# A change to a kernel

A Trainium2 kernel in raw Bass. Each change is traced through the code before it is run; then its result is given, and at the end why.

## The inputs

From the reference program:

~~~python
D_MODEL = 1024
BATCH = 1
SEQ = 512
DEPTH = 1
LRU_WIDTH = 512
LRU_BLOCKS = 8
LRU_BD = LRU_WIDTH // LRU_BLOCKS
LRU_C = 8.0
CONV_W = 4
DIFF_HEADS = 4
DIFF_HD = 64
DIFF_QBLK = 128
SWA_HEADS = 8
SWA_KV_HEADS = 2
SWA_GROUP = SWA_HEADS // SWA_KV_HEADS
SWA_HD = 64
WINDOW = 128
SWA_BLK = WINDOW
N_BRANCHES = 3
BRANCH_WIDTH = 512
REL_BUCKETS = 32
REL_MAX_DIST = 128
N_ATTN_HEADS = DIFF_HEADS + SWA_HEADS
N_EXPERTS = 32
TOP_K = 4
D_FF = 1024
SWIGLU_LIMIT = 7.0
SWIGLU_ALPHA = 1.702
MOE_BLK = 128
NORM_EPS = 1e-6
NEG_INF = -1e30
IN_SPLITS = (LRU_WIDTH, LRU_WIDTH,
             DIFF_HEADS * 2 * DIFF_HD, DIFF_HEADS * 2 * DIFF_HD, DIFF_HEADS * 2 * DIFF_HD,
             SWA_HEADS * SWA_HD, SWA_KV_HEADS * SWA_HD, SWA_KV_HEADS * SWA_HD,
             N_BRANCHES * D_MODEL)
IN_WIDTH = sum(IN_SPLITS)
DN_HEADS = 8
DN_HEAD_DIM = 64
DN_WIDTH = DN_HEADS * DN_HEAD_DIM
DN_CONV = 3
DN_CHUNK = 64
ATT_GROUPS = ((128, 1), (512, 4), (2048, 16))
N_GROUPS = 3
def setup_inputs(seed=0):
    out = dict(first_inputs(seed))
    for name, value in second_inputs(seed + 1).items():
        if name != "x":
            out[name + "_2"] = value
    return out
def setup_inputs(seed=0):
    import zlib
    import numpy as np
    out = dict(_drawn_inputs(seed))
    spreads = {}
    factors = {'norm_mix': 5.698,
     'norm_ffn': 2.866,
     'conv_b': 3.281,
     'lru_ba': 8.0,
     'lru_bx': 8.0,
     'diff_qnorm': 8.0,
     'diff_knorm': 8.0,
     'diff_lambda': 4.247,
     'diff_subln': 38.121,
     'swa_qnorm': 8.0,
     'swa_knorm': 8.0,
     'swa_sinks': 200.0,
     'b_router': 14.574,
     'b1': 8.0,
     'b2': 42.304,
     'dn_out_norm_w_2': 21.092,
     'attn_q_norm_w_2': 23.759,
     'attn_k_norm_w_2': 22.407,
     'norm2_w_2': 6.488}
    for name, (base, spread) in spreads.items():
        noise = np.random.default_rng([zlib.crc32(name.encode()), seed]).standard_normal(out[name].shape)
        drawn = base * np.exp(spread * noise) if base else spread * noise
        out[name] = jnp.asarray(drawn.astype(out[name].dtype))
    for name, factor in factors.items():
        out[name] = (out[name] * factor).astype(out[name].dtype)
    return out
~~~

## The kernel

This version passes the check below. Parts that the changes do not touch are left out, as marked.

~~~python
from contextlib import ExitStack, contextmanager
import math
import numpy as np
import concourse.bass as bass
from concourse import mybir
F32 = mybir.dt.float32
U32 = mybir.dt.uint32
I32 = mybir.dt.int32
F32R = mybir.dt.float32r
BF16 = mybir.dt.bfloat16
ACT = mybir.ActivationFunctionType
ALU = mybir.AluOpType
AX = mybir.AxisListType
P = 128
T = 512
TT = T // P
D = 1024
# ... lines 18 to 22 left out
HD = 64
E = 32
TOPK = 4
DFF = 1024
FFC = 2816 // P
# ... lines 28 to 120 left out
    for name, (_, n) in COLS.items():
# ... lines 122 to 134 left out
def product(nc, out, x, y, start, stop, gives=None):
    first = nc.tensor.matmul(out, x[0], y[0], start=start, stop=False)
    if gives is not None:
        first.then_inc(gives, 1)
    nc.tensor.matmul(out, x[1], y[0], start=False, stop=False)
    return nc.tensor.matmul(out, x[0], y[1], start=False, stop=stop)
class WeightRing:
    def __init__(self, nc, ctx):
        self.nc = nc
        self.buf, self.part = twin(nc, ctx, "weight_ring", [P, 12, UNIT_F])
        self.loaded = [ctx.enter_context(nc.semaphore(f"weights_loaded{s}")) for s in range(8)]
        self.used = ctx.enter_context(nc.semaphore("weights_used"))
# ... lines 147 to 150 left out
        self.taken = 0
        self.done = {"act": 0, "dve": 0}
        self.base = 0
# ... lines 154 to 156 left out
        self.base = self.issued = self.taken = self.done["act"] = self.done["dve"] = at
# ... lines 158 to 165 left out
    def size(self, t):
        dims = self.units[t][1]
        return dims[0] * dims[1]
    def view(self, where, slot, dims):
        return where[:, slot, 0:dims[0] * dims[1]].rearrange("p (a b) -> p a b", a=dims[0])
# ... lines 171 to 177 left out
    def load(self, sp, n):
        for _ in range(n):
# ... lines 180 to 182 left out
            source, dims = self.units[t]
# ... lines 184 to 186 left out
            view = self.view(self.buf, s, dims)
# ... lines 188 to 200 left out
    def ahead(self, who, eng, upto):
        end = len(self.units) if self.limit is None else self.limit
        while self.done[who] <= upto and self.done[who] < end:
            t = self.done[who]
            n = self.size(t)
            full, lo = self.buf[:, self.slot(t), 0:n], self.part[:, self.slot(t), 0:n]
            hi = self.part[:, self.hi_slot(t), 0:n]
            if who == "act":
                eng.wait_ge(self.loaded[self.slot(t)], self.landed(t))
                if t - self.base >= self.slots // 2:
                    eng.wait_ge(self.used, t - self.base - self.slots // 2 + 1)
                self.nc.scalar.activation(hi, full, ACT.Copy).then_inc(self.rounded, 1)
            else:
                eng.wait_ge(self.rounded, t - self.base + 1)
                self.nc.vector.tensor_tensor(lo, full, hi, ALU.subtract).then_inc(self.split, 1)
            self.done[who] += 1
    def take(self, pe):
        t = self.taken
        self.taken += 1
        pe.wait_ge(self.split, t - self.base + 1)
        dims = self.units[t][1]
        return self.view(self.part, self.hi_slot(t), dims), self.view(self.part, self.slot(t), dims)
def cols_of(w, k, c0, n=P):
    return w[0][:, k, c0:c0 + n], w[1][:, k, c0:c0 + n]
def build(nc, a, out):
    ctx = ExitStack()
    with ctx:
        dma_ok = ctx.enter_context(nc.allow_non_contiguous_dma(reason="weight tiles are strided"))
        ring = WeightRing(nc, ctx)
        def sb(stack, name, shape, dt=F32):
            return stack.enter_context(nc.sbuf_tensor(name, shape, dt))
        x_tok, x_part = twin(nc, ctx, "x_tok", [P, TT, D])
# ... lines 233 to 237 left out
        ps = ctx.enter_context(nc.psum_tensor("ps", [P, 8, 512], F32))
# ... lines 239 to 244 left out
        def col(name, j=0, n=1):
            base, _ = COLS[name]
            return cols[:, base + j:base + j + n]
        @contextmanager
        def stage(*names):
            with ExitStack() as s:
                sems = [s.enter_context(nc.semaphore(n)) for n in names]
                with nc.Block() as block:
                    yield [block] + sems
                nums = [x.num for x in sems]
                nc.all_engine_barrier(sems_to_clear=range(min(nums), max(nums) + 1))
# ... lines 256 to 260 left out
        ring.slots = 4
# ... lines 262 to 269 left out
        ring.add_pair(wide(w_in, 2560), DK, 512, by_rows=False)
# ... lines 271 to 323 left out
        with stage("c_loaded", "small_loaded", "const_loaded", *[f"x_loaded{t}" for t in range(TT)], *[f"tile_loaded{c}" for c in range(DK)],
# ... lines 325 to 329 left out
            def _(sp):
                sp.dma_start(c_raw, a["columns"][:, 0:DK]).then_inc(c_loaded, 16)
                for c in range(DK):
                    sp.dma_start(ring.buf[:, 4 + c, :], w_ada[P * c:P * c + P, 0:2048]).then_inc(tile_loaded[c], 16)
                    if c == 1:
                        sp.dma_start(cols[:, :], a["columns"]).then_inc(small_loaded, 16)
                for t in range(TT):
                    sp.dma_start(x_tok[:, t, :], a["x"][0, P * t:P * t + P, :]).then_inc(x_loaded[t], 16)
                sp.wait_ge(c_loaded, 16)
                sp.wait_ge(cond_ready, 1)
                ring.load(sp, 2)
# ... lines 341 to 359 left out
            def _(pe):
                pe.wait_ge(const_loaded, 16)
                for b in range(16):
                    pe.wait_ge(mod_summed, b // 8 + 1)
                    last = nc.tensor.matmul(ps[:, 0, b:b + 1], mod_sum[:, P * b:P * b + P], ones[:, 0:1], start=True, stop=True)
                last.then_inc(picked, 1)
            @block.vector
            def _(dve):
# ... lines 368 to 370 left out
                for c in range(1, DK):
# ... lines 372 to 375 left out
                    else:
                        for h in range(2):
                            part = slice(1024 * h, 1024 * h + 1024)
# ... lines 379 to 412 left out
        NORM = ["norm_summed", "norm_rooted", "norm_rows", "norm_turned", "norm_full", "norm_odd", "norm_hi", "norm_lo"]
        def norm_steps(sems, banks, scale, shift, full, hi, lo):
            summed, rooted, rows_ready, turned, full_ready, odd_ready, hi_ready, lo_ready = sems
# ... lines 416 to 467 left out
        def chan(buf, at_, n=BC, w=T):
# ... lines 469 to 495 left out
            def _(sp):
                sp.dma_start(lru_w[:, 0], a["lru_a"].rearrange("p (c j) -> p c j", c=BC)).then_inc(lru_loaded, 16)
                sp.dma_start(lru_w[:, 1], a["lru_x"].rearrange("p (c j) -> p c j", c=BC)).then_inc(lru_loaded, 16)
                sp.dma_start(onehot, a["bucket_onehot"]).then_inc(bias_loaded, 16)
                sp.dma_start(mask, a["bucket_mask"]).then_inc(bias_loaded, 16)
                sp.dma_start(rel_bias, a["rel_bias"]).then_inc(bias_loaded, 16)
                ring.load(sp, 2)
                sp.wait_ge(bias_summed, 1)
                sp.dma_start(bias_rows.ap(), rows).then_inc(bias_stored, 16)
                sp.wait_ge(bias_stored, 16)
                src = bass.AP(tensor=bias_rows.ap().tensor, offset=0, ap=[[1, P], [TOEP, 4], [1, 512]])
                sp.dma_start(shift_d, src).then_inc(shifted, 16)
                src = bass.AP(tensor=bias_rows.ap().tensor, offset=4 * TOEP + 256, ap=[[1, P], [TOEP, 8], [1, 256]])
                sp.dma_start(shift_s, src).then_inc(shifted, 16)
                ring.load(sp, 4)
                sp.wait_ge(lru_loaded, 32)
# ... lines 512 to 929 left out
        def stream(hT, elements, batches, units, order, sq, factors, v_turn, stats, s_buf, p_turned, sub=None, merge=None, side=None, lse_of=None, mods=None):
# ... lines 931 to 952 left out
            with stage("group_ready", "bank_free0", "bank_free1", "squared", "summed", "rooted", "factors_ready", "spread_ready",
# ... lines 954 to 997 left out
                    def _(pool):
                        for g, at in enumerate(mods["from"]):
                            if g:
                                pool.wait_ge(mod_added, DK * g)
                            if mods["after"][g]:
                                pool.wait_ge(mod_summed, mods["after"][g])
                            nc.gpsimd.memset(mods["sum"][g], 0.0)
                            pool.drain()
                            pool.dma_start(mods["sum"][g][0:1, :], a["b_ada"][0:1, at:at + 512]).then_inc(mod_started, 16)
                            for c in range(DK):
                                n = DK * g + c
                                if c and (mod_rooms[n] == mod_rooms[n - 1]):
                                    pool.wait_ge(mod_added, n)
                                elif c >= 2:
                                    pool.wait_ge(mod_added, n - 1)
                                pool.dma_start(mod_room(n), w_ada[P * c:P * c + P, at:at + 512]).then_inc(mod_loaded[mod_rooms[n]], 16)
# ... lines 1014 to 1314 left out
                def _(dve):
# ... lines 1316 to 1377 left out
                    def norm(i):
# ... lines 1379 to 1381 left out
                        total, recip = stats[:, 1, at:at + n], stats[:, 2, at:at + n]
# ... lines 1383 to 1403 left out
                    def gate(e):
# ... lines 1405 to 1583 left out
        stream(hT, elements, batches, units, order, scratch4, factors, v_turn, stats, s_buf, p_turned,
               mods={"from": (3072, 3584, 4096, 4608, 2048, 2560, 5120, 5632), "sum": [*g_ffn, *g_ffn, *g_mix, *g_ffn], "room": mod_tile[:, :],
                     "second": [g_mix[0]] * 4 + [g_mix[1], g_ffn[0], g_ffn[1], None], "after": (0, 0, 1, 2, 0, 3, 4, 0),
                     "cols": [mod_cols[:, 24 + 4 * g:28 + 4 * g] for g in range(4)] + [None] * 4},
               sub=dict(rows=[oT[:, 1, h, :] for h in range(4)], units=[4 * h + 3 for h in range(4)], wide=side_room[:, 7680:8192],
                        root=sub_root, gain=small[:, 40:41]),
               merge=dict(sources=[(oT[:, n], his[n], oT_part[:, n]) for n in range(3)], out=chan(xn_flat, 0, DK), branch=half_x(x_tok[:, :, :], 0), room_free=[("values_ready", 16)], gate_free=[("keys_scaled", 6)],
                          gate=work[:, 0:1024].rearrange("p (a b) -> p a b", a=2), gated=work[:, 1024:1536],
# ... lines 1592 to 1598 left out
                def _(sp):
                    ring.load(sp, 6 * NB)
# ... lines 1601 to 1626 left out
                def _(act):
                    def round_source(n):
                        full, hi, _ = sources[n]
                        nc.scalar.activation(hi, full, ACT.Copy).then_inc(source_rounded, 1)
                    round_source(0)
                    for p in range(2 * NB):
                        ring.ahead("act", act, first_unit + 3 * p + 1)
                        if p % 2 == 0 and p // 2 + 1 < NB:
                            round_source(p // 2 + 1)
                        for m in range(4):
                            i = 4 * p + m
                            ring.ahead("act", act, first_unit + 3 * p + 2 + m // 2)
                            act.wait_ge(gate_ready, i + 1)
                            if i >= 2:
                                act.wait_ge(merged, i - 1)
                            nc.scalar.activation(sig[:, i % 2, :], ps[:, m, :], ACT.Sigmoid).then_inc(sig_ready, 1)
# ... lines 1643 to 1663 left out
        def project_out(srcT, gate, load_x=None, more=()):
# ... lines 1665 to 1669 left out
                def _(sp):
                    if load_x is not None:
                        sp.dma_start(x_tok[:, :, :], load_x.rearrange("(t p) d -> p t d", p=P)).then_inc(x_loaded, 16)
                    for dst, src in more:
                        sp.dma_start(dst, src).then_inc(more_loaded, 16)
                    ring.load(sp, 4)
                    if more:
                        sp.wait_ge(more_loaded, 16 * len(more))
# ... lines 1678 to 1696 left out
                def _(act):
                    for k in range(DK):
                        nc.scalar.activation(hi[:, k, :], full[:, k, :], ACT.Copy).then_inc(rounded, 1)
                    for j in range(2):
                        ring.ahead("act", act, first_unit + 2 * j + 2)
                        for t in range(TT):
                            act.wait_ge(x_ready, 4 * j + t + 1)
                            nc.scalar.activation(ring.buf[:, 11 - 4 * j, 512 * t:512 * t + 512], x_tok[:, t, 512 * j:512 * j + 512], ACT.Square,
                                                 accum_out=small[:, 4 * j + t:4 * j + t + 1])
# ... lines 1706 to 1830 left out
                nc.tensor.matmul(ps[:, 1, 0:E * TT + E], K["before"], chosen[:, :, :].rearrange("p t e -> p (t e)"), start=True, stop=False)
# ... lines 1832 to 1971 left out
        y_stored = [ctx.enter_context(nc.semaphore(f"y_stored{n}")) for n in range(2)]
        def experts_pass(rounds, prefetched, sems, joined, routed=None):
# ... lines 1974 to 2036 left out
            def load_tile(sp, t, o, src, dims):
                rows = dims[0] // 2
                for part in range(2):
                    q, slot, half, _ = t.half(o + part)
                    if not (t.first and prefetched):
                        sp.wait_ge(used, q + (free0 - 7))
                    room = full_half((q, slot, half)).rearrange("p (a b) -> p a b", a=rows)
                    sp.dma_start(room, src[:, rows * part:rows * part + rows, :]).then_inc(loaded[2 * slot + half], 16)
# ... lines 2045 to 2118 left out
            def on_tensor(pe):
# ... lines 2120 to 2179 left out
                def turn(t):
# ... lines 2181 to 2188 left out
                    if not t.last:
                        pe.wait_ge(xg_ready, t.i + 2 if t.more else t.i + 1)
                        for s in range(2):
                            pe.wait_ge(hidden_ready, t.i * 2 + (s + 1))
# ... lines 2193 to 2195 left out
                with when_needed(pe):
                    if not prefetched:
                        nc.tensor.nop().then_inc(used, 8)
                    each_turn(pe, prologue, turn)
            def on_scalar(act):
                def round_half(t, o):
                    h = t.half(o)
                    act.wait_ge(loaded[2 * h[1] + h[2]], t.landed(o))
                    act.wait_ge(used, h[0] + (free0 - 3))
# ... lines 2205 to 2213 left out
                def read_out(t):
                    buf = 1 - t.parity
                    act.wait_ge(y_free, t.i)
                    act.wait_ge(used, t.half(3 if t.last else 11)[0] + (1 + free0))
                    nc.scalar.activation(y_out[:, buf, :], ps[:, 6:8, :].rearrange("p b n -> p (b n)"), ACT.Copy).then_inc(y_read, 1)
                def prologue(t):
# ... lines 2220 to 2223 left out
                    else:
                        act.nop().then_inc(w_rounded, 4)
# ... lines 2226 to 2228 left out
                def round_hidden(i):
                    for s in range(2):
                        act.wait_ge(turned, i * 2 + (s - 1))
                        nc.scalar.activation(hid_hi[:, 4 * s:4 * s + 4, :],
                                             ps[:, 4 + s, :].rearrange("p (c n) -> p c n", c=4), ACT.Copy).then_inc(hid_rounded, 1)
# ... lines 2234 to 2264 left out
            def clear_bias(act):
# ... lines 2266 to 2268 left out
                act.nop().then_inc(y_read, 1)
            def on_vector(dve):
                def split_half(t, o):
                    h = t.half(o)
                    dve.wait_ge(w_rounded, h[0] + 1)
                    nc.vector.tensor_tensor(lo_half(h), full_half(h), hi_half(h), ALU.subtract).then_inc(w_split, 1)
# ... lines 2275 to 2310 left out
                def split_hidden(i):
                    for s in range(2):
                        dve.wait_ge(hid_rounded, i * 2 + (s - 1))
                        nc.vector.tensor_tensor(hid_lo[:, 4 * s:4 * s + 4, :],
                                                ps[:, 4 + s, :].rearrange("p (c n) -> p c n", c=4),
                                                hid_hi[:, 4 * s:4 * s + 4, :], ALU.subtract).then_inc(hid_ready, 1)
                def turn(t):
                    if not t.first and not t.last:
                        split_hidden(t.i)
                    if not t.last:
# ... lines 2321 to 2329 left out
                        dve.wait_ge(used, t.half(7)[0] + (1 + free0))
                        for s in range(2):
                            pairs = ps[:, 2 * s:2 * s + 2, :].rearrange("p b (n two) -> p b n two", two=2)
                            half = slice(512 * s, 512 * s + 512)
# ... lines 2334 to 2341 left out
                        for s in range(2):
                            half = slice(512 * s, 512 * s + 512)
                            dve.wait_ge(act_ready, t.i * 2 + (s + 1))
                            nc.vector.scalar_tensor_tensor(lin[:, half], lin[:, half], 1.0, glu[:, half], ALU.add, ALU.mult)\
                                .then_inc(hidden_ready, 1)
# ... lines 2347 to 2351 left out
                        if not t.first:
                            for o in range(12, 16):
                                split_half(t, o)
                                if o == 13 and not t.more:
                                    split_hidden(t.i + 1)
# ... lines 2357 to 2361 left out
        rooms = lambda n: ring.buf[:, n:n + 2, :].rearrange("p s n -> p (s n)").rearrange("p (t d) -> p t d", t=TT)
# ... lines 2363 to 2367 left out
        pass_sems = ["hot_ready", "table_ready", "table_read", "x_turned", "xg_rounded", "xg_ready", "up_read",
                     "glu_ready", "act_ready", "hidden_ready", "turned", "hid_rounded", "hid_ready", "y_read", "y_free",
                     "b1_loaded", "b1_rounded", "b1_ready", "w_rounded", "w_split", "b2_summed", "b2_added", "halves_used"]
        first_tiles = ring.units[block2_at:block2_at + 2]
        route_sems = ["tables_loaded", "first_rounded", "hf_even", "hf_odd", "h_turned", "h_ready", "h_stored", "turned_logits", "logits_copied",
                      "logits_ready", "hot_made", "rows_made", "tops_ready", "exps_ready", "chosen_ready", "places_ready", "slots_ready", "table_made",
# ... lines 2374 to 2385 stand in the diff
            of_pass = experts_pass(0, True, sems[0:n + 8], joined, (tables_made, rows_cleared, h_ready, h_stored, parts_ready, in_pass))
            of_rounds = experts_pass(T // P - 1, False, sems[n + 8:2 * n + 16], joined)
            halves_used = sems[n - 1]
            @block.sync
            def _(sp):
# ... lines 2391 to 2393 left out
                rows_of = lambda j: y_rows[:, :].rearrange("(t p j) d -> j p t d", p=P, j=TOPK)[j]
                sp.wait_ge(y_stored[0], 16 * (E // 2 - 1))
                sp.wait_ge(y_stored[1], 16 * (E // 2 - 2))
# ... lines 2397 to 2415 stand in the diff
                of_pass[1](pool)
                of_rounds[1](pool)
            @block.tensor
            def _(pe):
                of_router[2](pe)
                of_pass[2](pe)
                of_rounds[2](pe)
            @block.scalar
            def _(act):
                of_router[3](act, of_pass[5])
                of_pass[3](act)
                of_rounds[3](act)
                def scale_rows(t):
# ... lines 2429 to 2435 stand in the diff
                    nc.scalar.activation(junk[:, t, :], x_tok[:, t, :], ACT.Square, accum_out=small[:, 8 + t:9 + t])
                    act.drain()
                    nc.scalar.activation(small[:, 12 + t:13 + t], small[:, 8 + t:9 + t], ACT.Sqrt, scale=1.0 / D, bias=col("eps")).then_inc(rooted, 1)
# ... lines 2439 to 2441 left out
            def _(dve):
# ... lines 2443 to 2445 left out
                def invert(t):
                    dve.wait_ge(rooted, t + 1)
                    nc.vector.reciprocal(small[:, 8 + t:9 + t], small[:, 12 + t:13 + t])
                    dve.drain().then_inc(inverted, 1)
                total, gate = xn_tok, gate_rows[:, 1, :]
                dve.wait_ge(first_rows, 16 * TT)
                for t in range(TT):
                    nc.vector.tensor_scalar(total[:, t, :], total[:, t, :], soft[:, t, 0:1], None, ALU.mult)
                for j, rows in ((1, second_rows), (2, third_rows)):
                    dve.wait_ge(rows, 16 * TT)
                    dve.drain()
# ... lines 2457 to 2472 stand in the diff
                    else:
                        nc.vector.scalar_tensor_tensor(total[:, t, :], last, weight, total[:, t, :], ALU.mult, ALU.add)
                        dve.drain()
                        nc.vector.tensor_tensor(total[:, t, :], total[:, t, :], gate, ALU.mult)
                        dve.drain()
# ... lines 2478 to 2483 stand in the diff
        ring.restart(block2_at)
        ring.limit = None
        experts.close()
        moe.close()
        first_block.close()
        arena, arena_part = (x[:, 8:12, :].rearrange("p s n -> p (s n)") for x in (ring.buf, ring.part))
        h1T_lo = in_ring(ring.part)
# ... lines 2491 to 2510 left out
        w_ab_lo = arena_part[:, 2048:2304].rearrange("p (k n) -> p k n", k=DK)
        w_ab_hi = arena_part[:, 2304:2560].rearrange("p (k n) -> p k n", k=DK)
# ... lines 2513 to 2520 left out
        first_unit = ring.taken
        x_mid = nc.dram_tensor("x_mid", (T, D), F32).ap()
        with stage(*NORM, "x_stored", "ab_loaded", "w_ab_rounded", "w_ab_ready", "abT_ready", "abT_read", "ab_ready", "ab_biased", "ab_exp", "g_ready", "cum_ready",
                   "cum_read", "group_ready", "convolved", "silued", "squared", "sums_ready", "norms_root", "norms_ready",
                   "turned", "turned_k", "turned_v", "gates_ready") as (
                block, *norm_sems, x_stored, ab_loaded, w_ab_rounded, w_ab_ready, abT_ready, abT_read, ab_ready, ab_biased, ab_exp, g_ready, cum_ready,
# ... lines 2527 to 2529 left out
            norm_lo = norm_sems[-1]
            norm_root, norm_factors, norm_rows, norm_turn, norm_to_hi, norm_to_lo = norm_steps(
                norm_sems, (2, 3, 4, 5), lambda k: col("norm1", k), None, None, *h1T)
            @block.sync
            def _(sp):
                for _ in range(2):
                    ring.landed_before(sp)
                sp.dma_start(x_mid.rearrange("(t p) d -> p t d", p=P), x_tok[:, :, :]).then_inc(x_stored, 16)
                sp.dma_start(w_ab, w_in2[:, 2048:2080].rearrange("(k p) n -> p k n", p=P)).then_inc(ab_loaded, 16)
                sp.dma_start(masks[:, :, :], a["joins"].rearrange("p (m i) -> p m i", i=HD)).then_inc(ab_loaded, 16)
                ring.load(sp, 8)
                sp.wait_ge(ab_loaded, 32)
                sp.wait_ge(x_stored, 16)
            @block.tensor
            def _(pe):
# ... lines 2545 to 2577 left out
                for n in range(2, 12):
                    if n % 2 == 0:
                        w = ring.take(pe)
                    if n >= 4:
                        pe.wait_ge(convolved, n - 3)
# ... lines 2583 to 2586 left out
                    if n == 11:
                        pe.wait_ge(group_ready, n + 1)
                        nc.tensor.nop().then_inc(ring.used, 1)
# ... lines 2590 to 2624 left out
            def _(act):
                act.nop().then_inc(ring.rounded, 1)
# ... lines 2627 to 2633 left out
                for n in range(12):
# ... lines 2635 to 2646 left out
                    if n == 6:
# ... lines 2648 to 2654 left out
                        act.drain().then_inc(gates_ready, 1)
                    act.wait_ge(convolved, n + 1)
# ... lines 2657 to 2743 left out
        joined, kbg = room[8:10], room[10:12]
# ... lines 2745 to 2759 left out
        with stage(*[f"{n}{d}" for n in per_unit for d in range(2)], "k_dec_ready", "ws_ready", "v_ready", "o_one_read", "updated", "o_two_ready",
# ... lines 2761 to 2781 left out
            def _(pe):
# ... lines 2783 to 2793 left out
                def step(d, m, t, k):
                    b0, b1 = 2 * d, 2 * d + 1
                    tok = lambda q: slice(P * t + HD * q, P * t + HD * q + HD)
# ... lines 2797 to 2997 left out
            def _(dve):
                def step(d, m, t, k):
                    b0, b1 = 2 * d, 2 * d + 1
                    e = qkT[m % 2][d]
                    if k == 0:
# ... lines 3003 to 3006 left out
                        nc.vector.tensor_tensor(e, ps[:, b0, :], joined[d], ALU.add).then_inc(rows_read[d], 1)
                    elif k == 1:
# ... lines 3009 to 3018 left out
                        nc.vector.tensor_tensor(heads(t_sb[d]), along(eye_c), heads(t_sb[d]), ALU.subtract).then_inc(t0_made[d], 1)
# ... lines 3020 to 3022 left out
                        nc.vector.tensor_tensor(heads(tT[d]), along(eye_c), heads(tT[d]), ALU.subtract).then_inc(tt_ready[d], 1)
                        if d == 0 and m == 0:
                            ring.ahead("dve", dve, z_unit + 1)
                    elif k in (5, 7, 9, 11, 13):
                        l = (k - 3) // 2
                        if l < 5:
                            dve.wait_ge(d_ready[d], 4 * m + l)
                            nc.vector.tensor_tensor(t_sb[d], t_sb[d], ps[:, b0, :], ALU.subtract).then_inc(t_ready[d], 1)
                        dve.wait_ge(dt_ready[d], 5 * m + l)
                        nc.vector.tensor_tensor(tT[d], tT[d], ps[:, b1, :], ALU.subtract).then_inc(tt_ready[d], 1)
                def turn(m, n, part):
                    i = 2 * m + n
                    pair = ps[:, 4:6, :].rearrange("p b (x c v) -> p x b c v", x=2, c=BC)
                    if part == 0:
                        dve.wait_ge(ws_ready, i + 1)
                        nc.vector.tensor_tensor(pairs(v_new), pairs(u_of[n]), pair[:, 0], ALU.subtract).then_inc(v_ready, 1)
# ... lines 3039 to 3071 left out
        with stage("squared", "sums_ready", "rooted", "rows_ready", "turned") as (
                block, squared, sums_ready, rooted, rows_ready, turned):
            @block.sync
            def _(sp):
                ring.load(sp, 2)
            @block.tensor
            def _(pe):
                for n, t in enumerate(tiles_in_order):
                    pe.wait_ge(rows_ready, n + 1)
                    for c in range(BC):
                        last = nc.tensor.transpose(ps[:, 4 + n, P * c:P * c + P], v_tok[:, t, P * c:P * c + P], ident)
                    last.then_inc(turned, 1)
            @block.scalar
            def _(act):
                for pair in tile_pairs:
                    nc.scalar.activation(v_tok[:, pair, :], dn_out[:, pair, :], ACT.Square).then_inc(squared, 1)
                act.wait_ge(sums_ready, 1)
                nc.scalar.activation(roots, sums, ACT.Sqrt, scale=1.0 / HD, bias=col("eps")).then_inc(rooted, 1)
                ring.ahead("act", act, first_unit)
                for n, t in enumerate(tiles_in_order):
                    act.wait_ge(turned, n + 1)
                    act.wait_ge(rows_ready, TT)
                    nc.scalar.activation(dn_out[:, :, P * t:P * t + P], ps[:, 4 + n, :].rearrange("p (c n) -> p c n", c=BC), ACT.Copy)
            @block.vector
            def _(dve):
# ... lines 3097 to 3105 left out
                dve.wait_ge(rooted, 1)
# ... lines 3107 to 3110 left out
                for t in tiles_in_order:
                    nc.vector.tensor_tensor(v_tok[:, t, :].rearrange("p (h v) -> p h v", h=8), z[:, t, :].rearrange("p (h v) -> p h v", h=8),
                                            roots[:, t, :].unsqueeze(2).to_broadcast([P, 8, HD]), ALU.mult).then_inc(rows_ready, 1)
# ... lines 3114 to 3134 left out
        for g in range(3):
# ... lines 3136 to 3148 left out
            for c in range(BC):
# ... lines 3150 to 3152 left out
                rows = [slice(HD * p, HD * p + HD) for p in range(2)]
# ... lines 3154 to 3178 left out
        hi_b = arena_part[:, 0:2048].rearrange("p (c t) -> p c t", c=BC)
        order = lay_out(elements, batches, units, out_after=("evict", 23), after=[[], [("w_sum",)]], lse=True)
        stream(h1T, elements, batches, units, order, squares2, factors2, v_turn2, stats2, s_buf2, p_turned2,
               merge=dict(sources=[(dn_out[:, :, :], half_x(x_part[:, :, :], 0), dn_out_part[:, :, :]), (o_bT, hi_b, o_g_part[:, 0])],
                          out=chan(xn_flat, 0, DK), branch=half_x(x_tok[:, :, :], 1), early=v_room, room_free=[], gate_free=[], gate=arena[:, 6656:7680].rearrange("p (a b) -> p a b", a=2), gated=arena[:, 7680:8192], after=[[], [("weights_read", 13)]]),
               side=side, lse_of=dict(sums=stats2[:, 1, :], lse=lse, turned=lse_t, most=lse_m, selector=selector, out=o_g,
                           parts=parts_room[:, 0:3 * T].rearrange("h (g t) -> h g t", g=3), selector_parts=parts_room[:, 3 * T:4 * T]))
        project_out((chan(xn_flat, 0, DK), h1T_hi, as_chunks(xn_part[:, :, :])), None, load_x=x_mid)
        att.close()
        ffn = ctx.enter_context(ExitStack())
        actT, actT_lo = twin(nc, ffn, "ffn_hidden", [P, FFC, T])
# ... lines 3190 to 3203 stand in the diff
                norm_turn(pe, 1)
                w = ring.take(pe)
                for k in range(DK):
                    if k + 2 < DK:
                        norm_turn(pe, k + 2)
                    pe.wait_ge(norm_lo, k + 1)
                    for m in range(2):
                        last = product(nc, ps[:, m, :], cols_of(w, k, P * m), (h1T_hi[:, k, :], h1T_lo[:, k, :]), k == 0, k == DK - 1)
                        if k == DK - 1:
                            last.then_inc(up_ready, 1)
                for j in range(1, FFC):
                    w = ring.take(pe)
                    for m in range(2):
                        n = 2 * j + m
                        if n >= 8:
                            pe.wait_ge(raw_ready, n - 7)
                        for k in range(DK):
# ... lines 3221 to 3230 stand in the diff
                norm_root(act, True)
                for k in range(DK):
                    norm_to_hi(act, k)
                act.wait_ge(pads_ready, 1)
                for j in range(FFC):
                    ring.ahead("act", act, first_up + j + 1)
                    for m in range(2):
                        n = 2 * j + m
                        act.wait_ge(up_ready, n + 1)
                        if j >= 4:
                            act.wait_ge(convolved, n - 7)
# ... lines 3242 to 3253 stand in the diff
                    norm_to_lo(dve, k)
                nc.vector.memset(raw2[:, :, :, 0:1], 0.0)
                nc.vector.memset(raw2[:, :, :, T + 1:T + 2], 0.0)
# ... lines 3257 to 3262 stand in the diff
                        dve.wait_ge(raw_ready, 2 * j + m + 1)
                        nc.vector.tensor_scalar(dst, src[:, 0:T], col("ffn_conv", 3 * f), None, ALU.mult)
                        for k in range(1, 3):
                            dve.drain()
                            last = nc.vector.scalar_tensor_tensor(dst, src[:, k:k + T], col("ffn_conv", 3 * f + k), dst, ALU.mult, ALU.add)
                        last.then_inc(convolved, 1)
                    if j >= 1:
# ... lines 3270 to 3320 stand in the diff
              ("x", "b_ada", "w_ada", "w_in", "w_branch", "w_out", "w_router", "w1", "b1", "w2", "b2", "rel_bias", "w_in_2",
               "w_dn_out_2", "w_attn_out_2", "w_o_2", "w_ffn_up_2", "w_ffn_down_2")}
    c = constants()
# ... lines 3324 to 3351 left out
~~~

## The check

Each version is built for the chip and then run in the instruction-level simulator with its race detector on. The run must end, and the outputs must be finite and agree with the reference within bounds. A version can fail by a data race, a semaphore race, a deadlock, NaN or inf, wrong values, a read of memory that it has not written, or a refusal by the build. The simulator fills memory that was never written with NaN and refuses most reads of bytes that still belong to an earlier tile.

## Change 1, to the kernel above

~~~diff
--- before.py
+++ after.py
@@ -2374,12 +2374,12 @@
                       "weights_ready", "weights_turned", "tables_made", "rows_cleared", "bias_made", "parts_rounded", "parts_ready"]
         with stage(*pass_sems, *[f"tiles_loaded{n}" for n in range(8)], *[f"late_{n}" for n in pass_sems], *[f"late_tiles_loaded{n}" for n in range(8)],
                    *NORM, *route_sems, "joined", "first_rows", "second_rows", "third_rows", *[f"last_rows{t}" for t in range(TT)], "x_ready", "tiles_loaded",
-                   "unit_rounded", "rooted", "inverted") as (
+                   "next_loaded", "unit_rounded", "rooted", "inverted") as (
                 block, *sems):
             n = len(pass_sems)
             of_route = 2 * n + 16 + len(NORM)
             routing = sems[of_route:of_route + len(route_sems)]
-            joined, first_rows, second_rows, third_rows, *last_rows, x_ready, tiles_loaded, unit_rounded, rooted, inverted = \
+            joined, first_rows, second_rows, third_rows, *last_rows, x_ready, tiles_loaded, next_loaded, unit_rounded, rooted, inverted = \
                 sems[of_route + len(route_sems):]
             of_router, in_pass = route(sems[2 * n + 16:of_route], *routing)
             tables_made, rows_cleared, h_ready, h_stored, parts_ready = (routing[route_sems.index(n)] for n in ("tables_made", "rows_cleared", "h_ready", "h_stored", "parts_ready"))
@@ -2397,19 +2397,22 @@
                 def load_rows(j, landed):
                     for t in range(TT):
                         sp.dma_start(y_of[j][t], rows_of(j)[:, t, :]).then_inc(landed, 16)
+                def load_tile(u):
+                    tile, dims = first_tiles[u]
+                    sp.dma_start(ring.view(ring.buf, u, dims), tile).then_inc(next_loaded if u else tiles_loaded, 16)
                 load_rows(0, first_rows)
                 sp.wait_ge(halves_used, 12 * E - 4)
                 sp.wait_ge(y_stored[1], 16 * (E // 2 - 1))
+                sp.wait_ge(y_stored[0], 16 * (E // 2))
                 load_rows(1, second_rows)
-                sp.wait_ge(y_stored[0], 16 * (E // 2))
                 load_rows(2, third_rows)
-                for u, (tile, dims) in enumerate(first_tiles):
-                    sp.dma_start(ring.view(ring.buf, u, dims), tile).then_inc(tiles_loaded, 16)
+                load_tile(0)
                 sp.wait_ge(halves_used, 12 * E)
                 sp.wait_ge(y_stored[1], 16 * (E // 2))
                 for t in range(TT):
                     sp.dma_start(y_of[3][t], rows_of(3)[:, t, :]).then_inc(last_rows[t], 16)
-                sp.wait_ge(tiles_loaded, 32)
+                load_tile(1)
+                sp.wait_ge(next_loaded, 16)
             @block.gpsimd
             def _(pool):
                 of_router[1](pool)
@@ -2429,7 +2432,7 @@
                     act.wait_ge(inverted, t + 1)
                     nc.scalar.activation(xn_tok[:, t, :], x_tok[:, t, :], ACT.Identity, scale=small[:, 8 + t:9 + t], bias=0.0)
                 act.wait_ge(halves_used, 12 * E)
-                act.wait_ge(tiles_loaded, 32)
+                act.wait_ge(tiles_loaded, 16)
                 nc.scalar.activation(ring.part[:, 4, :], ring.buf[:, 0, :], ACT.Copy).then_inc(unit_rounded, 1)
                 for t in range(TT):
                     act.wait_ge(x_ready, t + 1)
@@ -2457,16 +2460,13 @@
                     for t in range(TT):
                         nc.vector.scalar_tensor_tensor(total[:, t, :], y_of[j][t], soft[:, t, j:j + 1], total[:, t, :], ALU.mult, ALU.add)
                 dve.drain()
-                for t in range(2):
-                    nc.vector.tensor_tensor(total[:, t, :], total[:, t, :], gate, ALU.mult)
-                    dve.drain()
-                    nc.vector.tensor_tensor(total[:, t, :], total[:, t, :], x_tok[:, t, :], ALU.add)
-                dve.wait_ge(unit_rounded, 1)
-                nc.vector.tensor_tensor(ring.part[:, 0, :], ring.buf[:, 0, :], ring.part[:, 4, :], ALU.subtract)
+                nc.vector.tensor_tensor(total[:, 0, :], total[:, 0, :], gate, ALU.mult)
+                dve.drain()
+                nc.vector.tensor_tensor(total[:, 0, :], total[:, 0, :], x_tok[:, 0, :], ALU.add)
                 for t in range(TT):
                     last, weight = y_of[3][t], soft[:, t, 3:4]
                     dve.wait_ge(last_rows[t], 16)
-                    if t < 2:
+                    if t == 0:
                         nc.vector.scalar_tensor_tensor(last, last, weight, gate, ALU.mult, ALU.mult)
                         dve.drain()
                         nc.vector.tensor_tensor(x_tok[:, t, :], total[:, t, :], last, ALU.add).then_inc(x_ready, 1)
@@ -2478,6 +2478,8 @@
                         nc.vector.tensor_tensor(x_tok[:, t, :], x_tok[:, t, :], total[:, t, :], ALU.add).then_inc(x_ready, 1)
                     if t:
                         invert(t - 1)
+                dve.wait_ge(unit_rounded, 1)
+                nc.vector.tensor_tensor(ring.part[:, 0, :], ring.buf[:, 0, :], ring.part[:, 4, :], ALU.subtract)
                 invert(TT - 1)
                 nc.vector.tensor_scalar(xn_tok[:, TT - 1, :], x_tok[:, TT - 1, :], small[:, 7 + TT:8 + TT], None, ALU.mult)
         reset_ring()
@@ -3190,14 +3192,25 @@
         raw2 = arena[:, 0:4 * 2 * (T + 2)].rearrange("p (b m t) -> p b m t", b=4, m=2)
         conv2 = xn_flat.rearrange("p (b m t) -> p b m t", b=4, m=2)
         first_up = ring.taken
-        with stage(*NORM, "pads_ready", "up_ready", "raw_ready", "convolved", "gates_ready", "hidden_ready") as (
-                block, *norm_sems, pads_ready, up_ready, raw_ready, convolved, gates_ready, hidden_ready):
+        first_down = first_up + FFC
+        ND = FFC // 2
+        AHEAD = 3
+        hid_hi2 = arena_part[:, 4 * 2 * (T + 2):4 * 2 * (T + 2) + AHEAD * 2 * T].rearrange("p (b k t) -> p b k t", b=AHEAD, k=2)
+        with stage(*NORM, "pads_ready", "up_ready", "raw_ready", "convolved", "gates_ready", "hidden_ready",
+                   "hid_rounded", "hid_split", "down_ready", "rows_ready", "stored") as (
+                block, *norm_sems, pads_ready, up_ready, raw_ready, convolved, gates_ready, hidden_ready,
+                hid_rounded, hid_split, down_ready, rows_ready, stored):
+            down_bank = lambda t, h: (2 * t + 4) % 8 + h
             norm_lo = norm_sems[-1]
             norm_root, norm_factors, norm_rows, norm_turn, norm_to_hi, norm_to_lo = norm_steps(
                 norm_sems, (4, 5, 6, 7), lambda k: col("norm2", k), None, None, *h1T)
             @block.sync
             def _(sp):
-                ring.load(sp, FFC)
+                ring.load(sp, FFC + ND)
+                for t in range(TT):
+                    sp.wait_ge(rows_ready, t + 1)
+                    sp.dma_start(out[0, P * t:P * t + P, :], x_tok[:, t, :]).then_inc(stored, 16)
+                sp.wait_ge(stored, 16 * TT)
             @block.tensor
             def _(pe):
                 norm_turn(pe, 0)
@@ -3221,10 +3234,27 @@
                             last = product(nc, ps[:, n % 8, :], cols_of(w, k, P * m), (h1T_hi[:, k, :], h1T_lo[:, k, :]), k == 0, k == DK - 1,
                                            ring.used if j and m == k == 0 else None)
                         last.then_inc(up_ready, 1)
-                pe.wait_ge(up_ready, 2 * FFC)
-                nc.tensor.nop().then_inc(ring.used, 1)
+                for j in range(ND):
+                    w = ring.take(pe)
+                    pe.wait_ge(hid_split, j + 1)
+                    for t in range(TT):
+                        if j == 0:
+                            pe.wait_ge(raw_ready, 2 * FFC - 6 + 2 * t)
+                        for h in range(2):
+                            for k in range(2):
+                                tok = slice(P * t, P * t + P)
+                                last = product(nc, ps[:, down_bank(t, h), :], (hid_hi2[:, j % AHEAD, k, tok], actT_lo[:, 2 * j + k, tok]),
+                                               cols_of(w, k, 512 * h, 512), j == 0 and k == 0, j == ND - 1 and k == 1,
+                                               ring.used if t == h == k == 0 else None)
+                        if j == ND - 1:
+                            last.then_inc(down_ready, 1)
             @block.scalar
             def _(act):
+                def round_hidden(j):
+                    act.wait_ge(hidden_ready, 2 * j + 2)
+                    if j >= AHEAD:
+                        act.wait_ge(ring.used, first_down - ring.base + j - AHEAD + 1)
+                    nc.scalar.activation(hid_hi2[:, j % AHEAD], actT[:, 2 * j:2 * j + 2, :], ACT.Copy).then_inc(hid_rounded, 1)
                 def silu(j):
                     act.wait_ge(convolved, 2 * j + 1)
                     nc.scalar.activation(conv2[:, j % 4, 0, :], conv2[:, j % 4, 0, :], ACT.Silu).then_inc(gates_ready, 1)
@@ -3242,12 +3272,22 @@
                         nc.scalar.activation(raw2[:, j % 4, m, 1:1 + T], ps[:, n % 8, :], ACT.Copy).then_inc(raw_ready, 1)
                     if j >= 1:
                         silu(j - 1)
+                    if j >= FFC - 4 and j < FFC - 4 + AHEAD:
+                        round_hidden(j - (FFC - 4))
                 silu(FFC - 1)
+                for j in range(ND):
+                    ring.ahead("act", act, first_down + j + 1)
+                    if j + AHEAD < ND:
+                        round_hidden(j + AHEAD)
             @block.vector
             def _(dve):
                 def hidden(j):
                     dve.wait_ge(gates_ready, j + 1)
-                    nc.vector.tensor_tensor(actT[:, j, :], conv2[:, j % 4, 0, :], conv2[:, j % 4, 1, :], ALU.mult)
+                    nc.vector.tensor_tensor(actT[:, j, :], conv2[:, j % 4, 0, :], conv2[:, j % 4, 1, :], ALU.mult).then_inc(hidden_ready, 1)
+                def split_hidden(j):
+                    dve.wait_ge(hid_rounded, j + 1)
+                    nc.vector.tensor_tensor(actT_lo[:, 2 * j:2 * j + 2, :], actT[:, 2 * j:2 * j + 2, :], hid_hi2[:, j % AHEAD], ALU.subtract)\
+                        .then_inc(hid_split, 1)
                 norm_factors(dve, True)
                 norm_rows(dve)
                 for k in range(DK):
@@ -3257,6 +3297,8 @@
                 dve.drain().then_inc(pads_ready, 1)
                 for j in range(FFC):
                     ring.ahead("dve", dve, first_up + j + 1)
+                    if j > FFC - 4:
+                        split_hidden(j - (FFC - 3))
                     for m in range(2):
                         f = j + FFC * m
                         dst, src = conv2[:, j % 4, m, :], raw2[:, j % 4, m, :]
@@ -3270,51 +3312,15 @@
                         hidden(j - 1)
                         dve.drain()
                 hidden(FFC - 1)
-        first_down = ring.taken
-        ND = FFC // 2
-        hid_hi2 = arena_part[:, 0:4 * 2 * T].rearrange("p (b k t) -> p b k t", b=4, k=2)
-        with stage("hid_rounded", "hid_split", "down_ready", "rows_ready", "stored") as (
-                block, hid_rounded, hid_split, down_ready, rows_ready, stored):
-            @block.tensor
-            def _(pe):
                 for j in range(ND):
-                    w = ring.take(pe)
-                    pe.wait_ge(hid_split, j + 1)
-                    for t in range(TT):
-                        for h in range(2):
-                            for k in range(2):
-                                tok = slice(P * t, P * t + P)
-                                last = product(nc, ps[:, 2 * t + h, :], (hid_hi2[:, j % 4, k, tok], actT_lo[:, 2 * j + k, tok]),
-                                               cols_of(w, k, 512 * h, 512), j == 0 and k == 0, j == ND - 1 and k == 1)
-                        if j == ND - 1:
-                            last.then_inc(down_ready, 1)
-                    if j < ND - 1:
-                        last.then_inc(ring.used, 1)
-            @block.scalar
-            def _(act):
-                for j in range(ND):
-                    if j >= 4:
-                        act.wait_ge(ring.used, first_down - ring.base + j - 3)
-                    nc.scalar.activation(hid_hi2[:, j % 4], actT[:, 2 * j:2 * j + 2, :], ACT.Copy).then_inc(hid_rounded, 1)
-                    ring.ahead("act", act, first_down + j + 1)
-            @block.vector
-            def _(dve):
-                for j in range(ND):
-                    dve.wait_ge(hid_rounded, j + 1)
-                    nc.vector.tensor_tensor(actT_lo[:, 2 * j:2 * j + 2, :], actT[:, 2 * j:2 * j + 2, :], hid_hi2[:, j % 4], ALU.subtract)\
-                        .then_inc(hid_split, 1)
                     ring.ahead("dve", dve, first_down + j + 1)
+                    if j + AHEAD < ND:
+                        split_hidden(j + AHEAD)
                 for t in range(TT):
                     dve.wait_ge(down_ready, t + 1)
-                    nc.vector.tensor_tensor(x_tok[:, t, :], x_tok[:, t, :], ps[:, 2 * t:2 * t + 2, :].rearrange("p b n -> p (b n)"),
+                    nc.vector.tensor_tensor(x_tok[:, t, :], x_tok[:, t, :],
+                                            ps[:, down_bank(t, 0):down_bank(t, 0) + 2, :].rearrange("p b n -> p (b n)"),
                                             ALU.add).then_inc(rows_ready, 1)
-            @block.sync
-            def _(sp):
-                ring.load(sp, ND)
-                for t in range(TT):
-                    sp.wait_ge(rows_ready, t + 1)
-                    sp.dma_start(out[0, P * t:P * t + P, :], x_tok[:, t, :]).then_inc(stored, 16)
-                sp.wait_ge(stored, 16 * TT)
 _OUTS = [((1, T, D), "float32")]
 def host_arrays(i):
     arrays = {k: np.ascontiguousarray(i[k]) for k in
~~~

### Trace

1. Hunks in order.
- MoE stage: new semaphore `next_loaded`, named and unpacked after `tiles_loaded`.
- Its sync queue: local `load_tile(u)` into `ring.buf` slot u; the full `y_stored[0]` wait moves ahead of `load_rows(1, ...)`; unit 1 loads last; the final wait is `next_loaded`.
- Its scalar queue: `tiles_loaded` 32 becomes 16.
- Its vector queue: the gate pre-multiply covers only t=0, and the unit-0 subtraction moves behind the t loop.
- Final FFN: two stages become one. Sync loads `FFC + ND` units, PE runs the down products on banks from `down_bank`, Act gets `round_hidden`, DVE gets `split_hidden`, and `hid_hi2` has 3 rooms at offset 4112.

2. Names. The stage list ends with x_ready, tiles_loaded, next_loaded, unit_rounded, rooted, inverted, and the unpack has the same order. `n` and `of_route` count only earlier names. That stage now has 46+16+8+25+14 = 109 semaphores, and the ring adds about a dozen, against the 256 on the core, of which some are reserved. The local `load_tile` lies in another scope than the one in `experts_pass`.

3. Can the earlier `y_stored[0]` wait (16*16 = 256) hang? The removed form had the same wait one line later, with only `load_rows(1)` between. The consumers of `second_rows` sit in the vector tail, behind the expert passes on that queue, so no expert store can depend on those rows. Rows j=1 are merely read later than before. No cycle.

4. Tile loads. Unit 0 keeps its position, after `halves_used >= 12E-4`. Only it increments `tiles_loaded`, so `act.wait_ge(tiles_loaded, 16)` means all of it landed; the Trainium skill says of DMA that only the full 16 does. Unit 1 has its own semaphore, so no mixed count arises. Does anything use slot 1 between the old and the new load time? The assignments of `y_of` and `junk` are left out. In the earlier version tile 1 was already in flight beside the row loads, and had to survive `junk` and all the `y_of` reads until the stage ended, so those bytes were already reserved. Loading later only relaxes the release of the slot. `sp.wait_ge(next_loaded, 16)` lands it before the stage barrier, and the next stage's `landed_before` pair follows.

5. Vector tail, t=0: total*gate, drain, total + x_tok, wait `last_rows[0]`, scale `last`, drain, then x_tok = total + last. The Trainium skill says a Vector read after write needs more than program order; a drain stands between the last write of `total[:, 0, :]` and its read. t=1 now takes the else arm: total = last*weight+total, drain, times gate, drain, x_tok + total. That is the same sum, and `total[:, 1, :]` was not gated beforehand, so there is no double gating. The moved subtraction waits `unit_rounded`, which Act raises before its x_ready loop and which depends on `halves_used` and unit 0 only. Then `invert(3)` waits for rooted 4, which follows x_ready 4, already raised. No cycle, and slot 0 is rewritten inside the stage as before.

6. Room of `hid_hi2`. UNIT_F is 2048 (the `w_ada` 0:2048 load fills a slot), so the arena has 8192 columns. raw2 takes 4*2*514 = 4112, and hid_hi2 takes 3*2*512 = 3072, ending at 7184. Are `buf` and `part` one storage? The ring alone is 12*2048*4 = 96 KiB; two copies plus two x_tok copies (16 KiB each) would be 224 KiB, over the roughly 208 usable. So twin must be two views of the same bytes, and the offset 4112 is what keeps hid_hi2 off raw2, now alive together. Could h1T lie there? Its definition, `in_ring`, is left out. A 4096-column block cannot fit in columns 4112 to 8192 (4080), and raw2 already excludes lower columns while h1T is read. conv2 is in xn_flat. Disjoint on what is printed.

7. Banks. Up product n sits in bank n%8. The last eight, n=36..43, sit in banks 4,5,6,7,0,1,2,3. `down_bank`: t=0 gives 4,5; t=1 gives 6,7; t=2 gives 0,1; t=3 gives 2,3. Waits are raw_ready 38, 40, 42, 44. Act raises raw_ready to n+1 on evacuating n, so 38 covers banks 4,5 and 44 covers 2,3. The start flag is set once per bank, at j==0, k==0, on the first of three products; the stop flag comes at j=10, k=1. One accumulation group per bank, so the zero-region warning is not met. DVE reads a pair after `down_ready >= t+1`, raised on the last h=1, k=1 product for that t; PE then writes other banks only.

8. Ring counts. Up j>=1 raises `used` on its first matmul; down j=0..10 does likewise at t=h=k=0, in place of the nop and the last-matmul increments. Totals: before 21+1+10 = 32, now 21+11 = 32. The Trainium skill says matmuls complete in program order, so the first matmul of a unit completing shows the previous unit finished.

9. hid_hi2 reuse. `round_hidden(3)` waits used >= first_down-base+1, which down 1's first matmul raises, so down 0, the reader of room 0, is finished. For j=10: +8, raised by down 8, frees down 7, and 10%3 = 7%3 = 1. DVE's split of j-3 also read that room; PE waited `hid_split` j-2 before down j-3, so it is ordered too.

10. Rounding and splitting. Act trips j=18,19,20 do round 0,1,2, waiting hidden_ready 2,4,6, raised by `hidden`. DVE trips 19,20,21 do split 0,1,2. Tail: Act rounds 3..10, DVE splits 3..10, each index once. Is split 10's read of actT[21] ordered behind `hidden(21)`, which has no drain? hidden_ready 22 gates round 10, whose hid_rounded 11 gates the split; closed through Act. Each split writes actT_lo over actT only after Act has read it.

11. Deadlock in the tail. Act j=0: ahead to first_down+1 waits for up 21 finished, raised by down 0's first matmul. Down 0 needs weight unit first_down (DVE `ahead` at trip 21, before its split 2), hid_split 1 and raw_ready 38, all earlier. Then round 3 needs down 1, which needs unit first_down+1 (DVE tail j=0, before split 3) and hid_split 2, already done. Middle, j=5: ahead to first_down+6 needs down 5's first matmul, whose hid_split 6 was done in trip 2; round 8 needs down 6, whose hid_split 7 came in trip 3. Last, j=10: ahead stops at len(units). PE in down 0 at t=3 waits raw_ready 44; Act trip 21 needs up_ready 44 and convolved 36, both independent of down. Sync loads all 33 before the stores; its slot wait is left out, but the last loads can depend only on down units that start earlier.

12. Weighing. No fault emerges. The riskiest new access is the down product into banks still holding up results, closed by `pe.wait_ge(raw_ready, 2 * FFC - 6 + 2 * t)`; next is hid_hi2 at 4112, closed by its offset past raw2. The remaining risk sits in the left-out ring.load and room lines. The forecast is that the version passes.

Verdict before the run: it passes the check (chance of passing: 88 in 100).

### Result

The version passed the check. It also gave the right result on a Trainium2 chip.

## Why change 1 passed

A near version failed with a semaphore race:

~~~text
SemaphoreRace: SP (I-5603) increments semaphore 192:tiles_loaded from 16 to 32 and is not ordered after Activation (I-9672)'s wait for it >= 16, which can be met by SP (I-5596) (incremented it to 16) and also by this update: on hardware the wait may pass after either.
~~~

From that version to this one:

~~~diff
--- before.py
+++ after.py
@@ -2375,10 +2375,10 @@
         with stage(*pass_sems, *[f"tiles_loaded{n}" for n in range(8)], *[f"late_{n}" for n in pass_sems], *[f"late_tiles_loaded{n}" for n in range(8)],
                    *NORM, *route_sems, "joined", "first_rows", "second_rows", "third_rows", *[f"last_rows{t}" for t in range(TT)], "x_ready", "tiles_loaded",
-                   "unit_rounded", "rooted", "inverted") as (
+                   "next_loaded", "unit_rounded", "rooted", "inverted") as (
                 block, *sems):
             n = len(pass_sems)
             of_route = 2 * n + 16 + len(NORM)
             routing = sems[of_route:of_route + len(route_sems)]
-            joined, first_rows, second_rows, third_rows, *last_rows, x_ready, tiles_loaded, unit_rounded, rooted, inverted = \
+            joined, first_rows, second_rows, third_rows, *last_rows, x_ready, tiles_loaded, next_loaded, unit_rounded, rooted, inverted = \
                 sems[of_route + len(route_sems):]
             of_router, in_pass = route(sems[2 * n + 16:of_route], *routing)
@@ -2400,5 +2400,5 @@
                 def load_tile(u):
                     tile, dims = first_tiles[u]
-                    sp.dma_start(ring.view(ring.buf, u, dims), tile).then_inc(tiles_loaded, 16)
+                    sp.dma_start(ring.view(ring.buf, u, dims), tile).then_inc(next_loaded if u else tiles_loaded, 16)
                 load_rows(0, first_rows)
                 sp.wait_ge(halves_used, 12 * E - 4)
@@ -2413,5 +2413,5 @@
                     sp.dma_start(y_of[3][t], rows_of(3)[:, t, :]).then_inc(last_rows[t], 16)
                 load_tile(1)
-                sp.wait_ge(tiles_loaded, 32)
+                sp.wait_ge(next_loaded, 16)
             @block.gpsimd
             def _(pool):
~~~

Change 1 lets Act start on unit 0 before unit 1 has loaded, so its wait falls from 32 to `act.wait_ge(tiles_loaded, 16)`. That wait is sound only if every other increment is ordered after the wait or after the increment that it counts. The line that keeps it so is `.then_inc(next_loaded if u else tiles_loaded, 16)`: `tiles_loaded` gets one increment, and 16 means unit 0 has landed. `sp.wait_ge(next_loaded, 16)` still lands unit 1 before the stage closes.

In the near version both loads raised `tiles_loaded`. The message names the pair: SP (I-5603) raises it "from 16 to 32", not ordered after Activation (I-9672)'s wait for >= 16, which SP (I-5596) is meant to meet. SP waits on `halves_used` and `y_stored[1]` between the loads, but never on unit 0's landing.

The rule comes from the message, and the Trainium skill's DMA page agrees: a DMA posts its 16 piecemeal, so two DMAs in flight on one semaphore can fill the count before the first has landed. Act could then round a partly loaded slot 0; no chip run of the near version is shown.

Before the change, the wait for 32 needed both loads in full, which protected the shared semaphore.

The trace in hindsight. The forecast was right. Step 4 decides it: "Unit 1 has its own semaphore, so no mixed count arises" is the point on which the near version failed. Step 12 ranked the `raw_ready` bank waits and the `hid_hi2` offset as riskiest instead; both hold as recounted (38, 40, 42, 44; 4112 + 3072 = 7184).

Some closures rest on left-out lines: step 4 on `y_of` and `junk`, step 6 on `twin` and `in_ring`, step 11 on the slot wait in `ring.load`. The pass settles these doubts for the simulated run, and the chip's right result agrees.

To carry over. When a wait on a semaphore shared by several DMAs is lowered so that it covers only the first, check that no later DMA raises that semaphore without being ordered after the wait or after the first DMA's increment.
